# A change to a kernel

A Trainium2 kernel in raw Bass. Each change is traced through the code before it is run; then its result is given, and at the end why.

## The inputs

From the reference program:

~~~python
D_MODEL = 1024
BATCH = 1
SEQ = 256
DEPTH = 1
NSA_HEADS = 8
NSA_KV_GROUPS = 2
NSA_HPG = NSA_HEADS // NSA_KV_GROUPS
NSA_HEAD_DIM = 64
CMP_LEN = 32
CMP_STRIDE = 16
CMP_HIDDEN = 256
SEL_BLOCK = 64
SEL_TOP_N = 16
N_LOCAL_SEL = 2
WINDOW = 512
Q_BLOCK = 128
RET_HEADS = 4
RET_QK_DIM = 128
RET_V_DIM = 256
RET_CHUNK = 128
ROPE_BASE = 10000.0
REL_BUCKETS = 32
REL_MAX_DIST = 128
N_GROUPS = 4
EXPERTS_PER_GROUP = 8
N_EXPERTS = N_GROUPS * EXPERTS_PER_GROUP
EXPERT_TOP_K = 2
EXPERT_FF = 256
EPS = 1e-6
NSA_Q_W = NSA_HEADS * NSA_HEAD_DIM
NSA_KV_W = NSA_KV_GROUPS * NSA_HEAD_DIM
RET_QK_W = RET_HEADS * RET_QK_DIM
RET_V_W = RET_HEADS * RET_V_DIM
SPLITS = (NSA_Q_W, 6 * NSA_KV_W, 3 * NSA_HEADS, RET_QK_W, RET_QK_W, RET_V_W, RET_V_W, D_MODEL, D_MODEL)
IN_PROJ_W = NSA_Q_W + 6 * NSA_KV_W + 3 * NSA_HEADS + 2 * RET_QK_W + 2 * RET_V_W + 2 * D_MODEL
kernel_name = 'hybrid_nsa_retention_hmoe_block'
_drawn_inputs = setup_inputs
def setup_inputs(seed: int = 0) -> dict:
    key = jax.random.key(seed)
    ks = jax.random.split(key, 24)
    f32 = jnp.float32
    def nrm(k, shape, scale):
        return jax.random.normal(k, shape, f32) * scale
    D = D_MODEL
    return {
        'x': nrm(ks[0], (BATCH, SEQ, D), 1.0),
        'rel_bias': nrm(ks[1], (REL_BUCKETS, NSA_HEADS), 0.5),
        'norm_mix': 1.0 + nrm(ks[2], (DEPTH, D), 0.01),
        'w_in': nrm(ks[3], (DEPTH, D, IN_PROJ_W), D ** -0.5),
        'cmp_pos_k': nrm(ks[4], (DEPTH, CMP_LEN, NSA_HEAD_DIM), 0.1),
        'cmp_k_w1': nrm(ks[5], (DEPTH, CMP_LEN * NSA_HEAD_DIM, CMP_HIDDEN), (CMP_LEN * NSA_HEAD_DIM) ** -0.5),
        'cmp_k_w2': nrm(ks[6], (DEPTH, CMP_HIDDEN, NSA_HEAD_DIM), CMP_HIDDEN ** -0.5),
        'cmp_pos_v': nrm(ks[7], (DEPTH, CMP_LEN, NSA_HEAD_DIM), 0.1),
        'cmp_v_w1': nrm(ks[8], (DEPTH, CMP_LEN * NSA_HEAD_DIM, CMP_HIDDEN), (CMP_LEN * NSA_HEAD_DIM) ** -0.5),
        'cmp_v_w2': nrm(ks[9], (DEPTH, CMP_HIDDEN, NSA_HEAD_DIM), CMP_HIDDEN ** -0.5),
        'ret_norm': 1.0 + nrm(ks[10], (DEPTH, RET_V_W), 0.01),
        'w_nsa_up': nrm(ks[11], (DEPTH, NSA_Q_W, D), NSA_Q_W ** -0.5),
        'w_ret_up': nrm(ks[12], (DEPTH, RET_V_W, D), RET_V_W ** -0.5),
        'w_out': nrm(ks[13], (DEPTH, D, D), D ** -0.5),
        'norm_ffn': 1.0 + nrm(ks[14], (DEPTH, D), 0.01),
        'w_router_group': nrm(ks[15], (DEPTH, D, N_GROUPS), D ** -0.5),
        'b_router_group': nrm(ks[16], (DEPTH, N_GROUPS), 0.01),
        'w_router_expert': nrm(ks[17], (DEPTH, D, N_EXPERTS), D ** -0.5),
        'b_router_expert': nrm(ks[18], (DEPTH, N_EXPERTS), 0.01),
        'moe_w_gate': nrm(ks[19], (DEPTH, N_EXPERTS, D, EXPERT_FF), D ** -0.5),
        'moe_w_up': nrm(ks[20], (DEPTH, N_EXPERTS, D, EXPERT_FF), D ** -0.5),
        'moe_w_down': nrm(ks[21], (DEPTH, N_EXPERTS, EXPERT_FF, D), EXPERT_FF ** -0.5),
        'norm_final': 1.0 + nrm(ks[22], (D,), 0.01),
    }
def setup_inputs(seed=0):
    import zlib
    import numpy as np
    out = dict(_drawn_inputs(seed))
    spreads = {}
    factors = {'norm_mix': 3.205,
     'cmp_pos_k': 23.311,
     'ret_norm': 37.26,
     'b_router_group': 40.152,
     'b_router_expert': 32.336,
     'norm_final': 180.055,
     'cmp_pos_v': 63.527,
     'norm_ffn': 8.0}
    for name, (base, spread) in spreads.items():
        noise = np.random.default_rng([zlib.crc32(name.encode()), seed]).standard_normal(out[name].shape)
        drawn = base * np.exp(spread * noise) if base else spread * noise
        out[name] = jnp.asarray(drawn.astype(out[name].dtype))
    for name, factor in factors.items():
        out[name] = (out[name] * factor).astype(out[name].dtype)
    return out
~~~

## The kernel

This version passes the check below. Parts that the changes do not touch are left out, as marked.

~~~python
from contextlib import ExitStack
import numpy as np
import concourse.bass as bass
from concourse import mybir
F32 = mybir.dt.float32
U32 = mybir.dt.uint32
ALU = mybir.AluOpType
ACT = mybir.ActivationFunctionType
AX = mybir.AxisListType.X
P = 128
D, S = 1024, 256
KT = D // P
TT = S // P
# ... lines 14 to 19 left out
RH, RQ, RV = 4, 128, 256
NG, EPG, NE, FF = 4, 8, 32, 256
EPS = 1e-6
C = 32
BE = P // C
NB = NE // BE
ROUNDS = S // C
# ... lines 27 to 29 left out
COLS = dict(q=0, kv=512, ga=1280, qr=1304, kr=1816, vr=2328, gr=3352, gate_a=4376, gate_r=5400)
# ... lines 31 to 41 left out
def shape_tables():
# ... lines 43 to 50 left out
    half = RQ // 2
    inv = (np.float32(10000.0) ** (-np.arange(half, dtype=np.float32) / np.float32(half))).astype(np.float32)
# ... lines 53 to 65 left out
    fold = np.tile(np.eye(C, dtype=np.float32), (P // C, 1))
    packed = np.concatenate([ident, mc, hm, io, rot, dec, tri, fold, io + np.float32(MEMBER)], 1)
    return dict(buckets=buckets, packed=np.ascontiguousarray(packed))
# ... lines 69 to 72 left out
C_ROT = C_IO + NE
# ... lines 74 to 76 left out
C_IOM = C_FOLD + C
C_END = C_IOM + C
# ... lines 79 to 89 left out
END_JOBS = [("urX", 3), ("urV", 4), ("urZ", 5), ("urW", 7), ("mT00", 2), ("mT01", 1), ("out0", 6), ("mT11", 0), ("out1", 5),
            ("mT10", 2), ("x2T00", 1), ("out2", 4), ("x2T01", 3), ("route0T", 2), ("route0", 0), ("out3", 1), ("x2T10", 2), ("out4", 3),
            ("pos0", 1), ("x2T11", 0), ("route1", 0), ("x2T12", 2), ("pos1", 2), ("counts", 2)]
PIECES = dict(out0=(0, 0, 512), out1=(0, 512, 1024), out2=(1, 0, 512), out3=(1, 512, 768), out4=(1, 768, 1024))
TURNED = dict(x2T00=("out0", 0, 4), x2T01=("out1", 4, 8), x2T10=("out2", 0, 4), x2T11=("out3", 4, 6), x2T12=("out4", 6, 8))
NTH = dict(vr=1, gr=2, ga=3, gb=4, un=5, ur=6)
BATCH_C = ["GU.c", "HT.c", "WT.c"]
# ... lines 97 to 103 stand in the diff
ROUND_N = [SEG_N["first"][b] + (NB - 1) * SEG_N["body"][b] + SEG_N["last"][b] for b in range(4)]
NBANK = 8
PLACE = {}
LAST_N = [0] * NBANK
_i = 0
for _job in JOBS:
    if isinstance(_job, tuple):
        _job, _b = _job
# ... lines 112 to 122 left out
DENSE = {b: (sum(list(BLOCK_COLS.values())[:i]), n) for i, (b, n) in enumerate(BLOCK_COLS.items())}
LAST_USE = dict(kv0="vs", kv1="vwg", q="qT1", qr="qr1", kr="kr1", w1k="hpk", w1v="hpv", vr0="vrW", vr1="vrW",
                gr0="grW", gr1="grW", ga0="gaW", ga1="gaW", gb0="gbW", gb1="gbW")
def build(nc, a, out):
    with ExitStack() as ctx:
        def sb(name, shape, dt=F32):
            return ctx.enter_context(nc.sbuf_tensor(name, shape, dt))
        def sem(name):
            return ctx.enter_context(nc.semaphore(name))
        bank = [ctx.enter_context(nc.psum_tensor(f"bank{i}", [P, 512], F32)) for i in range(NBANK)]
        full = [sem(f"full{i}") for i in range(NBANK)]
        emptied = [sem(f"emptied{i}") for i in range(NBANK)]
        def ps(job):
            return bank[PLACE[job][0]]
# ... lines 137 to 161 left out
        def early_small(rows, *shape):
# ... lines 163 to 166 left out
            return v.rearrange(f"p ({' '.join(names)}) -> p {' '.join(names)}", **dict(zip(names, shape)))
# ... lines 168 to 179 left out
        def small(*shape):
# ... lines 181 to 184 left out
            return v.rearrange(f"p ({' '.join(names)}) -> p {' '.join(names)}", **dict(zip(names, shape)))
# ... lines 186 to 210 left out
        late = sb("late", [P, 16])
# ... lines 212 to 223 left out
        nffn = cst[:, C_ROT:C_ROT + D]
# ... lines 225 to 230 left out
        fold = cst[:, C_FOLD:C_FOLD + C]
        iota = cst[:, C_IO:C_IO + NE]
        iota_member = cst[:, C_IOM:C_IOM + C]
# ... lines 234 to 254 left out
        o_sb = nsa[:, 1024:2048].rearrange("p (h n) -> p h n", h=2)
        m1 = cst[:, C_ROT + D:C_ROT + D + 512]
        hide = st[:, :].rearrange("p (f s) -> p f s", f=2)
        h2T = nsa[:, 0:1024].rearrange("p (k t) -> p k t", k=KT)
        xe = Tb[:, :].rearrange("p (t d) -> p t d", t=TT)
        final = pair_a[:, 0:2048].rearrange("p (t d) -> p t d", t=TT)
        squared = pair_a[:, 2048:4096].rearrange("p (t d) -> p t d", t=TT)
        xw = first_steps[:, :, 0:S]
        first_queries = first_steps[:, :, S:S + 512]
        x_squared = cst[:, C_ROT + D:C_ROT + D + 512]
# ... lines 265 to 275 left out
        s_brow, s_out, s_rep = sem("bias_rows_stored"), sem("out_stored"), sem("bias_table_repeated")
# ... lines 277 to 279 left out
        s_rs, s_rstd = sem("variance_ready"), sem("rstd_ready")
# ... lines 281 to 302 left out
        s_hch = sem("expert_vector_chain")
        s_P1, s_P6, s_P7 = sem("first_product"), sem("sixth_product"), sem("seventh_product")
        s_P1_kept, s_P6_read, s_P7_read = sem("first_product_kept"), sem("sixth_product_read"), sem("seventh_product_read")
        s_T1, s_T2, s_T3, s_T4 = (sem(f"weight_sum{i}") for i in range(1, 5))
        s_swished = sem("gate_quarter_swished")
        s_S, s_aS, s_rS = sem("h_sums"), sem("attention_sums"), sem("retention_sums")
        s_ga, s_gb = sem("attention_gate_tanh"), sem("retention_gate_tanh")
# ... lines 310 to 315 stand in the diff
                return pair_b[:, :]
            i = BLOCKS.index(block)
            return ring[:, (i % NSLOT) * SLOT:(i % NSLOT + 1) * SLOT]
        def loaded(block):
            if block == "out1":
                return s_out1, 16
            i = BLOCKS.index(block)
# ... lines 323 to 339 left out
        def weights_of(group):
            return dict(un=("upn",), ur=("upr0", "upr1")).get(group, (group + "0", group + "1"))
        def results(group):
# ... lines 343 to 345 left out
            return v[:, 0, 0:512], v[:, 0, 512:D], v[:, 1, 0:512], v[:, 1, 512:D]
# ... lines 347 to 352 left out
        GU = [b.rearrange("p (k j n) -> p k j n", k=2, j=BE)
              for b in (pair_a[:, :], slots[0], slots[1], slots[3], slots[2], pair_b[:, :], spare[:, :])]
        down_pairs = (pair_c[:, :], pair_d[:, :], nsa[:, 2048:6144], pair_e[:, :], pair_f[:, :])
        nf = cst[:, C_ROT:C_ROT + D]
        first_down = (nsa[:, 1024:2048], nf)
        extra_down = cst[:, C_ROT + D:C_ROT + 2 * D]
# ... lines 359 to 361 left out
        def down_home(i):
            return down_pairs[i // 2][:, i % 2 * 2 * D:(i % 2 + 1) * 2 * D]
        def down_half(i, h):
            return down_home(i)[:, h * D:(h + 1) * D]
# ... lines 366 to 381 left out
        def place(seg, job, r, b=0):
            i = SEG[seg].index(job)
            k = (i + SEG_BANK0[seg]) % 4
            base = LAST_N[k] + i // 4
            if seg != "first":
                base += SEG_N["first"][k]
            if seg == "last":
                base += (NB - 1) * SEG_N["body"][k]
            return k, r * ROUND_N[k] + b * SEG_N["body"][k] + base
        def step_full(*at):
            k, n = place(*at)
            return full[k], n + 1
        def step_out(*at):
            k, n = place(*at)
            return emptied[k], n + 1
        def piece_used(r, b, i):
            if i < PIECES_GU - 1:
                return s_used, (r * NB + b) * (PIECES_GU - 1) + i + 1
            return step_full("body", "GU.c", r, b)
# ... lines 401 to 404 left out
        def rounds(eng, body, name):
            left, ahead = body(0)
            more, over = f"{name}_more_rounds", f"{name}_rounds_over"
            eng.br_cond(left < 2, on_true=over, on_false=more).branch_hint(ahead)
            with nc.body(more, valid_engines=[eng.engine]):
                with eng.Fori(1, ROUNDS) as r:
                    with eng.If(r < left):
                        body(r)
# ... lines 413 to 415 left out
        def _(sp):
# ... lines 417 to 421 left out
            for i, ks in enumerate(FIRST):
# ... lines 423 to 425 left out
                w = slice(KT + ks[0] * (S + 512) if i else 0, KT + (ks[-1] + 1) * (S + 512))
# ... lines 427 to 440 left out
            def down_row(e, h=None):
# ... lines 442 to 445 left out
                at = e % 2 * 2 * D + (h or 0) * D
                return down_v[e // 2:e // 2 + 1].rearrange("e p n -> (e p) n")[:, at:at + (2 * D if h is None else D)]
            def first_gu(e):
                load_gu(e % NGU, e % BE, e - e % BE)
            def gu_half(e, k):
                w = slice(k * 2 * D, (k + 1) * 2 * D)
# ... lines 452 to 460 left out
            def round_dw(j, b):
# ... lines 462 to 466 left out
                first = j // 2
                row = down_v[first:NE // 2 - BE // 2 + first + 1][bass.ds(b * (BE // 2), 1)].rearrange("e p n -> (e p) n")
                sp.dma_start(down_home(j + BE), row[:, j % 2 * 2 * D:(j % 2 + 1) * 2 * D]).then_inc(s_dw_round[j], 16)
# ... lines 470 to 485 left out
            def vec(dst, src, s):
                sp.dma_start(dst, src.rearrange("(a n) -> a n", a=1).broadcast_to((P, D))).then_inc(s, 16)
# ... lines 488 to 531 left out
            def reload_dw(b):
                sp.wait_ge(*step_full("body", "O1.c", 0, b - 2))
# ... lines 534 to 542 left out
            def first_round():
# ... lines 544 to 548 left out
                for b in range(3, NB):
                    for j in range(BE - 1 if b == NB - 1 else BE):
                        reload_gu(b * BE + j)
                    if b == NB - 1:
                        e = NE - 1
                        sp.wait_ge(*piece_used(0, (e - NGU) // BE, (e - NGU) % BE))
                        home, source = GU[e % NGU].rearrange("p k j n -> p (k j n)"), expert(gate_up_v, BE - 1, NE - BE)
                        sp.dma_start(home[:, 0:2 * D], source[:, 0:2 * D]).then_inc(s_first_step, 16)
                        sp.dma_start(home[:, 2 * D:4 * D], source[:, 2 * D:4 * D]).then_inc(s_gu[e % NGU], 16)
                    reload_dw(b)
            def one_round(r):
# ... lines 560 to 566 stand in the diff
                    round_dw(j, 0)
                with sp.Fori(0, NB - 1) as b:
                    for j in range(BE):
                        sp.wait_ge(*piece_used(r, b, j))
                        load_gu(j, j, b * BE + BE)
                    sp.wait_ge(*step_full("body", "O1.c", r, b))
# ... lines 573 to 584 stand in the diff
            pool.memset(ones[:, :], 1.0).then_inc(s_ones, 1)
            pool.wait_ge(s_ms, 1)
            def rstd(n, col):
                pool.wait_ge(s_rs, n)
                pool.tensor_tensor(st[:, col + 32:col + 34], st[:, col:col + 2],
                                   late[:, 10:11].broadcast_to((P, 2)), ALU.pow).then_inc(s_rstd, 1)
            pool.memset(relb[:, :], 1.0).then_inc(s_relone, 1)
# ... lines 592 to 598 left out
            pool.tensor_tensor(route_fold, ident[:, ROUTE_ROWS[0]], ident[:, ROUTE_ROWS[1]], ALU.add).then_inc(s_fold, 1)
# ... lines 600 to 604 left out
            for i in range(2):
                for g in range(GROUPS):
                    win = X[:, i, g, :].rearrange("p (c u two) -> p u c two", u=8, two=2)
                    for hi in range(2):
                        ins = pool.tensor_tensor(Xb[:, i, 8 * hi:8 * hi + 8, g, 0:NCMP], win[:, :, hi:hi + NCMP, 0],
                                                 vecT[:, 24 + 16 * i + 8 * hi:32 + 16 * i + 8 * hi].unsqueeze(2).broadcast_to((P, 8, NCMP)), ALU.add)
# ... lines 611 to 619 left out
            link(pool.tensor_scalar(hid2[:, :], hid2[:, :], 0.044715, 1.0, ALU.mult, ALU.add))
            pool.tensor_tensor(hid2[:, :], hid2[:, :], hid[:, :], ALU.mult).then_inc(s_garg, 1)
            pool.wait_ge(s_th, 1)
            link(pool.tensor_scalar(hid2[:, :], hid2[:, :], 1.0, 1.0, ALU.mult, ALU.add))
            link(pool.tensor_tensor(hid2[:, :], hid2[:, :], hid[:, :], ALU.mult))
            for n in range(2):
                for g in range(GROUPS):
                    c0 = 64 + n * 32 + g * 16
                    ins = pool.tensor_copy(hidv[:, n, g * 64:(g + 1) * 64].rearrange("p (h c) -> p h c", h=4),
                                           hid2[:, c0:c0 + 16].unsqueeze(1).broadcast_to((P, 4, 16)))
# ... lines 630 to 632 left out
            def weighted(piece):
                t, c0, c1 = PIECES[piece]
                pool.wait_ge(*piece_ready(piece))
                pool.tensor_tensor(xe[:, t, c0:c1], x[:, t, c0:c1], nffn[:, c0:c1], ALU.mult).then_inc(s_xr, 1)
            def router_rstd(t):
                pool.wait_ge(s_rs, 6 + t)
                pool.tensor_tensor(st[:, 36 + t:37 + t], st[:, 4 + t:5 + t], late[:, 10:11], ALU.pow).then_inc(s_rstd, 1)
            pool.wait_ge(s_nffn, 16)
            weighted("out0")
            weighted("out1")
            router_rstd(0)
            weighted("out2")
            weighted("out3")
            weighted("out4")
            router_rstd(1)
            for t in range(TT):
                pool.wait_ge(s_rs, 8 + t)
                pool.tensor_tensor(late[:, 2 + t:3 + t], late[:, t:t + 1], late[:, 10:11], ALU.pow).then_inc(s_rstd, 1)
        @block.tensor
        def _(pe):
            def begin(job):
# ... lines 654 to 656 left out
                return bank[b]
# ... lines 658 to 662 left out
            def mm(o, l, r, s, e):
                return nc.tensor.matmul(o, l, r, start=s, stop=e)
            def features(job, block, c0s, n=512):
                o = begin(job)
                pe.wait_ge(*loaded(block))
                for i, c0 in enumerate(c0s):
                    for k in range(KT):
                        if job == "kvcT" and i == 0 and k % 2 == 0:
                            pe.wait_ge(s_h, k // 2 + 1)
                        ins = mm(o[:, i * S:(i + 1) * S], cols(block, n)[:, k, c0:c0 + P], hT[:, k, :], k == 0, k == KT - 1)
                done(job, ins)
            def tokens(job, block, ts, c0, w, n=512, h=hT):
                o = begin(job)
                pe.wait_ge(*loaded(block))
                for i, t in enumerate(ts):
                    for k in range(KT):
                        ins = mm(o[:, i * w:(i + 1) * w], h[:, k, t * P:(t + 1) * P], cols(block, n)[:, k, c0:c0 + w],
                                 k == 0, k == KT - 1)
                done(job, ins)
            def product(o, l, r, first=True, last=True, ks=None):
                n = l.shape[1]
                for k in ks or range(n):
                    ins = nc.tensor.matmul(o, l[:, k, :], r[:, k, :], start=first and k == 0, stop=last and k == n - 1, skip_group_check=True)
                return ins
            def transposes(job, srcs):
                o = begin(job)
                for i, s in enumerate(srcs):
                    ins = nc.tensor.transpose(o[:, i * P:(i + 1) * P], s, ident)
                done(job, ins)
            def scores(t, pr):
# ... lines 693 to 695 left out
                for b in range(2):
                    for i in range(2):
                        rows = slice(i * HD, (i + 1) * HD)
                        ins = mm(os[i][:, b * S:b * S + w], qT[rows, pr, t * P:(t + 1) * P],
# ... lines 700 to 1058 left out
            o2 = begin("out2")
# ... lines 1060 to 1067 left out
            o3 = begin("out3")
# ... lines 1069 to 1072 left out
            o4 = begin("out4")
# ... lines 1074 to 1084 left out
            def add(q, l, r, s, e, w=512):
                return nc.tensor.matmul(bank[4 + q][:, 0:w], l, r, start=s, stop=e, skip_group_check=True)
            def steps(seg, r, b, weights):
                def start(job):
                    k, n = place(seg, job, r, b)
                    pe.wait_ge(emptied[k], n)
                    return bank[k]
                def end(job, ins):
                    ins.then_inc(full[place(seg, job, r, b)[0]], 1)
                def out(job):
                    pe.wait_ge(*step_out(seg, job, r, b))
# ... lines 1096 to 1101 left out
                def gather_part(n, t, h, o):
                    ins = gather_steps(t, o, 4 * h, 4 * h + 4)
                    if t == 1:
                        ins.then_inc(full[place("body", f"G{h}.n", 0)[0]], 1)
                def gather(n):
                    g0 = start("G0.n")
# ... lines 1108 to 1111 left out
                    f0 = start("F0.n")
                    gather_steps(0, f0, 0, 2)
                    if isinstance(r, int):
                        g1 = start("G1.n")
# ... lines 1116 to 1120 left out
                    end("F0.n", gather_steps(1, f0, 0, 2))
                    end("G0.n", gather_steps(1, g0, 2, 4))
                    if not isinstance(r, int):
                        out("F0.n")
                        gather_rest(n)
                def gather_rest(n):
                    o = bank[place("first", "G1.n", r)[0]]
                    if not isinstance(r, int):
                        start("G1.n")
# ... lines 1130 to 1136 left out
                def weight_transposes(n):
# ... lines 1138 to 1141 left out
                    end(f"WT.c", ins)
                def gate_up():
                    o = start("GU.c")
                    for i in range(PIECES_GU):
                        w, _, wait, _ = weights[i]
                        halved = seg == "last" and isinstance(r, int) and i == PIECES_GU - 1
                        if not halved:
                            pe.wait_ge(*wait)
                        first = seg == "body" and isinstance(b, int) and b == 0
                        if first and i == 0:
                            pe.wait_ge(*step_out("first", "F0.n", r))
                        elif first and i == 1:
                            pe.wait_ge(*step_out("first", "G0.n", r))
                        elif i % 2 == 0:
                            if first:
                                gather_rest(n)
                                counts()
                            pe.wait_ge(*step_out("body", f"G{i // 2}.n", r, (NB - 1 if seg == "last" else b) - 1))
                        for k in range(2):
                            if halved:
                                pe.wait_ge(*(wait if k else (s_first_step, 16)))
                            for j in range(BE):
                                ins = mm(o[j * C:(j + 1) * C, :], hg[:, 2 * i + k, j * C:(j + 1) * C], w[:, k, j, :],
                                         i == 0 and k == 0, i == PIECES_GU - 1 and k == 1)
                            if first and i == 0 and k == 0:
# ... lines 1167 to 1169 left out
                    end("GU.c", ins)
                def turn_hidden():
# ... lines 1172 to 1175 left out
                    end("HT.c", ins)
                def down(h):
                    o = start(f"O{h}.c")
                    for j in range(BE):
                        pe.wait_ge(*weights[j][3][h])
                    for f in range(2):
                        for j in range(BE):
                            ins = mm(o[j * C:(j + 1) * C, :], hide[:, f, j * C:(j + 1) * C],
                                     weights[j][1][h][:, f, :], f == 0, f == 1)
                    end(f"O{h}.c", ins)
                def combine(h):
                    out(f"O{h}.c")
                    for t in range(TT):
                        ins = add(2 * t + h, selWT[:, t * P:(t + 1) * P], o_sb[:, h, :], False, False)
                n = r * NB + (NB - 1 if seg == "last" else b)
                if seg == "first":
                    gather(n)
                    return
                if seg == "last":
                    pe.wait_ge(s_nf, 16)
                    for h in range(2):
                        o = start(f"NF{h}.c")
                        end(f"NF{h}.c", mm(o[:, :], ones[0:1, :], nf[0:1, h * 512:(h + 1) * 512], True, True))
                gate_up()
                if seg == "body":
                    gather_half(n + 1, 0)
                turn_hidden()
                if seg == "body":
                    gather_half(n + 1, 1)
                weight_transposes(n)
                out("HT.c")
                if seg == "body":
                    down(0)
                    down(1)
                    out("WT.c")
# ... lines 1211 to 1231 stand in the diff
                    down_piece(q, 0, o)
                    down_piece(q, 1, o)
# ... lines 1234 to 1248 stand in the diff
                    for j in range(BE):
                        if isinstance(r, int):
                            e = b * BE + j
                            i = e % NGU
                            gu = e // NGU + 1 + extra_loads(i, e >= NGU)
                            downs, waits = zip(*[down_of(e, h) for h in range(2)])
                        else:
# ... lines 1256 to 1260 left out
                steps("first", r, 0, None)
                if isinstance(r, int):
                    for b in range(NB - 1):
                        steps("body", r, b, weights(b))
                    left = rounds_left(pe)
                    steps("last", r, 0, weights(NB - 1))
                    return left
                with pe.Fori(0, NB - 1) as b:
                    steps("body", r, b, weights(b))
                steps("last", r, 0, weights(NB - 1))
            rounds(pe, one_round, "tensor")
        @block.scalar
        def _(act):
# ... lines 1274 to 1278 left out
            def copy(job, dst, src, scale=1.0):
                freed(job, nc.scalar.activation(dst, src, ACT.Copy, scale=scale))
# ... lines 1281 to 1302 left out
            nc.scalar.activation(sg[:, :, :], vwin[:, :, P:P + 24], ACT.Tanh, scale=0.5).then_inc(s_sg, 1)
            act.wait_ge(s_ms, 2)
            for i, nm in enumerate(("cmp_k_w2", "cmp_v_w2")):
# ... lines 1306 to 1313 left out
            def exps(h):
                act.wait_ge(s_neg, h + 1)
                for t in range(TT):
                    for b in range(2):
                        p = prob[:, h % 4, b, t * P:(2 * t + 1) * P] if t == 0 else prob[:, h % 4, b, P:384]
                        ins = nc.scalar.activation(p, p, ACT.Exp, bias=mneg[:, t, h, b:b + 1],
                                                   accum_out=sums[:, t, h, b:b + 1])
# ... lines 1321 to 1327 left out
            def swish(t, n):
# ... lines 1329 to 1334 left out
                nc.scalar.activation(dst, src, ACT.Tanh, scale=0.5).then_inc(s_gt, 1)
# ... lines 1336 to 1357 left out
            nc.scalar.activation(hid2[:, :], hid2[:, :], ACT.Tanh, scale=0.7978845608028654).then_inc(s_th, 1)
# ... lines 1359 to 1362 left out
            for g in range(GROUPS):
                for r in range(2):
                    nc.scalar.activation(Kc[r * HD:(r + 1) * HD, g, r, :], o[r * HD:(r + 1) * HD, g * 16:(g + 1) * 16],
                                         ACT.Copy, scale=0.5).then_inc(s_ac, 1)
# ... lines 1367 to 1391 left out
            def gate_tanh(group, q):
                dst = {"ga": gate_a, "gb": gate_b}[group][:, q // 2, q % 2 * 512:q % 2 * 512 + 512]
                s = {"ga": s_ga, "gb": s_gb}[group]
                if q == 0:
                    ins = nc.scalar.activation(dst, take(f"{group}X")[:, :], ACT.Tanh, scale=0.5)
# ... lines 1397 to 1401 left out
                nc.scalar.activation(dst, results(group)[q], ACT.Tanh, scale=0.5).then_inc(s, 1)
# ... lines 1403 to 1426 left out
            def squares(i, piece):
                t, c0, c1 = PIECES[piece]
                act.wait_ge(*piece_ready(piece))
                if i > 0:
                    act.wait_ge(s_sq, i)
                nc.scalar.activation(x_squared[:, 0:c1 - c0], x[:, t, c0:c1], ACT.Square, scale=D ** -0.5,
                                     accum_out=st[:, 204 + i:205 + i]).then_inc(s_sq, 1)
# ... lines 1434 to 1440 left out
            def normed(t):
                act.wait_ge(s_rstd, 6 + t)
                act.wait_ge(s_xr, (2, 5)[t])
                nc.scalar.activation(xe[:, t, :], xe[:, t, :], ACT.Copy, scale=st[:, 36 + t:37 + t]).then_inc(s_xn, 1)
            def seed(q):
                act.wait_ge(*is_emptied(("out2", "out1", "out0", "urW")[q]))
                for piece, (t, c0, c1) in PIECES.items():
                    if (t, c0 // 512) == divmod(q, 2):
                        act.wait_ge(*piece_ready(piece))
                nc.scalar.activation(bank[4 + q][:, :], x[:, q // 2, (q % 2) * 512:(q % 2 + 1) * 512], ACT.Copy).then_inc(s_seed, 1)
            def exps_router(t):
                act.wait_ge(s_rm, 2 * t + 1)
                nc.scalar.activation(rt[:, t, 108:109], rt[:, t, 48:49], ACT.Copy, scale=-1.0).then_inc(s_ra, 1)
                act.wait_ge(s_ra, 2 * t + 1)
                nc.scalar.activation(rt[:, t, 110:114], rt[:, t, 40:44], ACT.Exp, bias=rt[:, t, 108:109],
                                     accum_out=rt[:, t, 109:110]).then_inc(s_re, 1)
                act.wait_ge(s_rm, 2 * t + 2)
                nc.scalar.activation(rt[:, t, 115:116], rt[:, t, 96:97], ACT.Copy, scale=-1.0).then_inc(s_ra, 1)
                act.wait_ge(s_ra, 2 * t + 2)
                nc.scalar.activation(rt[:, t, 106:107], rt[:, t, 97:98], ACT.Exp, bias=rt[:, t, 115:116]).then_inc(s_re, 1)
            squares(0, "out0")
            turned("x2T00")
            squares(1, "out1")
# ... lines 1464 to 1469 left out
            squares(2, "out2")
# ... lines 1471 to 1473 left out
            squares(3, "out3")
            turned("x2T11")
            exps_router(0)
            squares(4, "out4")
# ... lines 1478 to 1481 left out
            def steps(seg, r, b):
                def out_of(job, dst, src=slice(0, 512)):
                    k, _ = place(seg, job, r, b)
                    act.wait_ge(*step_full(seg, job, r, b))
                    nc.scalar.activation(dst, bank[k][:, src], ACT.Copy).then_inc(emptied[k], 1)
                def gathered():
                    out_of("G0.n", hg[:, 0:4, :].rearrange("p k s -> p (k s)"))
                def tanh():
                    act.wait_ge(*step_full(seg, "GU.c", r, b))
                    nc.scalar.activation(hid_e, bank[place(seg, "GU.c", r, b)[0]][:, 0:FF], ACT.Tanh, scale=0.5).then_inc(s_tanh, 1)
                if seg == "first":
                    out_of("F0.n", hg[:, 0:2, :].rearrange("p k s -> p (k s)"), slice(0, 2 * P))
                    return
                if seg == "body" and isinstance(b, int) and b == NB - 2:
                    act.wait_ge(*step_full("body", "O0.c", 0, NB - 3))
                    act.dma_start(nf[0:1, :], a["norm_final"].rearrange("(a n) -> a n", a=1)).then_inc(s_nf, 16)
                if seg == "last":
                    for h in range(2):
                        out_of(f"NF{h}.c", nf[:, h * 512:(h + 1) * 512])
                tanh()
                if seg == "body":
                    gathered()
                out_of("HT.c", hide.rearrange("p f s -> p (f s)"), slice(0, 2 * P))
                out_of("WT.c", selWT[:, :], slice(0, S))
                if seg == "body":
                    out_of("O0.c", o_sb[:, 0, :])
            def one_round(r):
                steps("first", r, 0)
                if isinstance(r, int):
                    for b in range(NB - 1):
                        steps("body", r, b)
                    left = rounds_left(act)
                    steps("last", r, 0)
                    return left
# ... lines 1516 to 1528 stand in the diff
                nc.scalar.activation(final[:, t, 0:512], final[:, t, 0:512], ACT.Copy, scale=late[:, 2 + t:3 + t]).then_inc(s_fq, 1)
            act.wait_ge(s_fq, TT)
            act.dma_start(out[0, P:2 * P, 0:512], final[:, 1, 0:512]).then_inc(s_out, 16)
        @block.vector
        def _(dve):
            chain = [0]
# ... lines 1535 to 1552 left out
            for t in range(TT):
                dve.wait_ge(s_x[t], 16)
                ins = V.tensor_tensor_reduce(gr[:, t, :], x[:, t, :], x[:, t, :], 1.0, 0.0, ALU.mult, ALU.add,
                                             st[:, 200 + t:201 + t])
            link(ins)
            tsc(st[:, 0:2], st[:, 200:202], 1.0 / D, EPS, ALU.mult, ALU.add).then_inc(s_rs, 1)
# ... lines 1559 to 1569 left out
            def rotate(nm, s, i, turns):
# ... lines 1571 to 1576 left out
                lo, hi = slice(0, 64), slice(64, P)
# ... lines 1578 to 1580 left out
                V.tensor_tensor(q, q, tmp, ALU.add).then_inc(s_rot, 1)
# ... lines 1582 to 1600 left out
            def left_sums(v, s, sums):
                a11, a12, a21, a22 = left(v)
                V.tensor_tensor(s[0], a21, a22, ALU.add).then_inc(sums, 1)
# ... lines 1604 to 1634 left out
            def fifth_product(group):
# ... lines 1636 to 1638 left out
                freed(f"{group}Z", V.tensor_tensor(c22, o[:, :], c21, ALU.add))
                o = take(f"{group}V")
                dve.wait_ge(*is_emptied(f"{group}Z"))
                freed(f"{group}V", V.tensor_tensor(c12, o[:, :], c22, ALU.add))
            def sixth_product(group):
# ... lines 1644 to 1646 left out
                V.tensor_tensor(c12, ps(f"{group}W")[:, :], c12, ALU.add).then_inc(s_P6_read, 1)
            def seventh_product(group):
                c22 = results(group)[3]
                dve.wait_ge(s_P7, NTH[group])
                V.tensor_tensor(c22, ps(f"{group}W")[:, :], c22, ALU.add).then_inc(s_P7_read, 1)
# ... lines 1652 to 1741 left out
            def swish(t, n):
# ... lines 1743 to 1748 left out
                else:
                    V.scalar_tensor_tensor(g, g, 1.0, y[:, t, n * 512:(n + 1) * 512], ALU.add, ALU.mult).then_inc(s_swished, 1)
# ... lines 1751 to 1772 left out
            def retained(t, hp):
# ... lines 1774 to 1781 left out
                tsc(st[:, 8 + 4 * i:10 + 4 * i], st[:, 120:124].rearrange("p (a b) -> p b a", b=2)[:, 1, :], EPS, None,
                    ALU.add, ALU.bypass).then_inc(s_rs, 1)
# ... lines 1784 to 1845 left out
            def merge(t, n):
                w = slice(n * 512, n * 512 + 512)
                V.tensor_tensor(gate_a[:, t, w], gate_a[:, t, w], gate_b[:, t, w], ALU.add).then_inc(s_mrg, 1)
# ... lines 1849 to 1883 left out
            def residual(piece):
                t, c0, c1 = PIECES[piece]
# ... lines 1886 to 1889 left out
            def partial_variance():
                dve.wait_ge(s_sq, 4)
                link(V.scalar_tensor_tensor(st[:, 200:201], st[:, 206:207], EPS, st[:, 207:208], ALU.add, ALU.add))
            def variance(t):
                dve.wait_ge(s_sq, (2, 5)[t])
                if t == 0:
                    ins = V.scalar_tensor_tensor(st[:, 4:5], st[:, 204:205], EPS, st[:, 205:206], ALU.add, ALU.add)
                else:
                    ins = V.tensor_tensor(st[:, 5:6], st[:, 200:201], st[:, 208:209], ALU.add)
                ins.then_inc(s_rs, 1)
            def places(t):
                o = take(f"pos{t}")
                V.tensor_tensor(selG[:, t, :, :], iota_member.unsqueeze(1).broadcast_to((P, BE, C)),
                                o[:, 0:BE].unsqueeze(2).broadcast_to((P, BE, C)), ALU.is_equal).then_inc(s_sel, 1)
                freed(f"pos{t}", tsc(posm[:, t, :], o[:, 0:NE], -MEMBER, None, ALU.add, ALU.bypass))
                dve.wait_ge(*is_emptied(f"pos{t}"))
            def batch_cols(v, t, c):
                return v[:, t, bass.ds(c * BE, BE)].unsqueeze(2).broadcast_to((P, BE, C))
            def chosen(m, t, c):
                V.tensor_tensor(selG[:, t, :, :], iota[:, 0:C].unsqueeze(1).broadcast_to((P, BE, C)),
                                batch_cols(posm, t, c), ALU.is_equal).then_inc(s_sel, 1)
            def router(t):
# ... lines 1912 to 1915 left out
                freed(f"route{t}", V.scalar_tensor_tensor(rt[:, t, 8:44], o[:, 0:NE + NG], st[:, 36 + t:37 + t], rbias[:, :], ALU.mult, ALU.add))
# ... lines 1917 to 1921 left out
                link(V.scalar_tensor_tensor(masked, rt[:, t, 60:64].unsqueeze(2).broadcast_to((P, NG, EPG)), NEG, le, ALU.mult, ALU.add))
# ... lines 1923 to 1928 left out
                V.tensor_tensor(comb1[:, t, :], onehot[:, t, 0, :], onehot[:, t, 1, :], ALU.add).then_inc(s_member, 1)
# ... lines 1930 to 1943 left out
            def count_rounds():
# ... lines 1945 to 1947 left out
                link(tsc(nround[:, 8:16], iota[:, 0:ROUNDS], -float(C), nround[:, 0:1], ALU.mult, ALU.add))
                link(tsc(nround[:, 8:16], nround[:, 8:16], 0.0, None, ALU.is_gt, ALU.bypass))
                link(V.tensor_reduce(nround[:, 1:2], nround[:, 8:16], AX, ALU.add))
                V.tensor_copy(nround_i[:, :], nround[:, 1:2]).then_inc(s_nr, 1)
            def routing_weights():
                dve.wait_ge(s_re, 4)
                link(tsc(rt[:, :, 107:108], rt[:, :, 106:107], 1.0, None, ALU.add, ALU.bypass))
# ... lines 1955 to 1961 left out
                for t in range(TT):
                    ins = V.scalar_tensor_tensor(comb[:, t, :], onehot[:, t, 1, :], rt[:, t, 121:122], comb[:, t, :], ALU.mult, ALU.add)
                link(ins)
            def steps(seg, r, b):
                n = r * NB + b
                def out_of(job, dst, src=slice(0, 512)):
                    k, _ = place(seg, job, r, b if seg == "body" else 0)
                    dve.wait_ge(*step_full(seg, job, r, b if seg == "body" else 0))
                    V.tensor_copy(dst, bank[k][:, src]).then_inc(emptied[k], 1)
                def gathered():
                    out_of("G1.n", hg[:, 4:8, :].rearrange("p k s -> p (k s)"))
                def hidden():
                    dve.wait_ge(s_tanh, n + 1)
                    k, _ = place(seg, "GU.c", r, b if seg == "body" else 0)
                    V.scalar_tensor_tensor(hid_e, hid_e, 1.0, bank[k][:, 0:FF], ALU.add, ALU.mult).then_inc(s_hch, 1)
                    dve.wait_ge(s_hch, n + 1)
                    V.tensor_tensor(hid_e, hid_e, bank[k][:, FF:2 * FF], ALU.mult).then_inc(emptied[k], 1)
# ... lines 1979 to 1986 left out
                if seg == "first":
                    if not isinstance(r, int):
                        V.tensor_scalar(posm[:, :, :], posm[:, :, :], -float(C), None, ALU.add, ALU.bypass).then_inc(s_shift, 1)
# ... lines 1990 to 1992 left out
                    out_of("G0.n", hg[:, 2:4, :].rearrange("p k s -> p (k s)"), slice(0, 2 * P))
# ... lines 1994 to 2000 left out
                if seg == "body":
                    dve.wait_ge(s_w, n + 1)
                    select(b + 1)
                hidden()
                if seg == "body":
                    gathered()
                    dve.wait_ge(*step_full(seg, "WT.c", r, b))
                    select_weights(n + 1, b + 1)
                    out_of("O1.c", o_sb[:, 1, :])
# ... lines 2010 to 2017 stand in the diff
                    for b in range(NB - 1):
                        steps("body", r, b)
                    left = rounds_left(dve)
                    steps("last", r, NB - 1)
                    return left
# ... lines 2023 to 2046 stand in the diff
def expert_rows(gate, up, down):
    def by_row(w):
        return w[0].reshape(NB, BE, KT // 2, 2, P, FF).transpose(0, 2, 4, 3, 1, 5)
    gate_up = np.stack([by_row(gate), by_row(up)], 5).reshape(NE, P, 2 * KT * FF)
    halves = down[0].reshape(NE, FF // P, P, 2, D // 2).transpose(0, 3, 2, 1, 4).reshape(NE, 2, P, D)
    last = down[0][NE - BE:].reshape(BE, FF // P, P, 2, 2, 256).transpose(4, 1, 3, 2, 0, 5)
    halves[NE - BE:] = last.reshape(BE, 2, P, D)
    pairs = halves.reshape(NE // 2, 2, 2, P, D).transpose(0, 3, 1, 2, 4).reshape(NE // 2, P, 4 * D)
    pairs[0] = np.concatenate([halves[0].reshape(-1), halves[1].transpose(1, 0, 2).reshape(-1)]).reshape(P, 4 * D)
    return dict(moe_gate_up=gate_up, moe_down=pairs)
def columns(x, w_qr, norm_mix, norm_ffn, ret_norm, pos_k, pos_v):
# ... lines 2058 to 2062 left out
    return dict(first_steps=steps, vec_cols=np.concatenate(rows, 0).T)
W_IN = dict(kv0=(512, 1024), kv1=(1024, 1304), q=(0, 512), qr=(1304, 1816), kr=(1816, 2328), vr0=(2328, 2840), vr1=(2840, 3352),
            gr0=(3352, 3864), gr1=(3864, 4376), ga0=(4376, 4888), ga1=(4888, 5400), gb0=(5400, 5912), gb1=(5912, 6424))
def dense_rows(w_in, w1k, w1v, nsa_up, ret_up, w_out):
    whole = dict(w1k=(w1k, 0, 16), w1v=(w1v, 0, 16), upn=(nsa_up, 0, 4), upr0=(ret_up, 0, 4), upr1=(ret_up, 4, 8))
    made = []
    for b in DENSE:
        if b in W_IN:
            w, k0, k1, c0, c1 = w_in, 0, KT, *W_IN[b]
        elif b in ("out0", "out1"):
            c0 = 512 * int(b[3])
            w, k0, k1, c1 = w_out, 0, KT, c0 + 512
        else:
            w, k0, k1 = whole[b]
            c0, c1 = 0, w.shape[2]
        if b == "out1":
            made.append(w[0][:, c0:c1].reshape(KT, P, 2, 256).transpose(1, 2, 0, 3).reshape(P, -1))
            continue
        made.append(w[0][k0 * P:k1 * P, c0:c1].reshape(k1 - k0, P, c1 - c0).transpose(1, 0, 2).reshape(P, -1))
    return dict(dense=np.concatenate(made, 1))
def kernel(**inputs):
# ... lines 2084 to 2089 left out
    w_qr = inputs["w_in"][0][:, slice(*W_IN["qr"])]
    tables.update(columns(inputs["x"], w_qr, *(inputs[n] for n in ("norm_mix", "norm_ffn", "ret_norm", "cmp_pos_k", "cmp_pos_v"))))
# ... lines 2092 to 2096 left out
    out = nc.dram_tensor("out_0", (1, S, D), F32, kind="ExternalOutput").ap()
# ... lines 2098 to 2100 left out
~~~

## The check

Each version is built for the chip and then run in the instruction-level simulator with its race detector on. The run must end, and the outputs must be finite and agree with the reference within bounds. A version can fail by a data race, a semaphore race, a deadlock, NaN or inf, wrong values, a read of memory that it has not written, or a refusal by the build. The simulator fills memory that was never written with NaN and refuses most reads of bytes that still belong to an earlier tile.

## Change 1, to the kernel above

~~~diff
--- before.py
+++ after.py
@@ -97,7 +97,8 @@
 PIECES_GU = KT // 2
 ROUTE_ROWS = (slice(0, NG + NE), slice(64, 64 + NG + NE))
 FINAL_C = ["NF0.c", "NF1.c"]
-SUMMED = ((0, 0), (1, 0), (0, 1), (1, 1))
+SUMMED = [(t, half, columns, part) for half, columns, part in ((0, slice(0, 512), 4), (1, slice(0, 256), 6), (1, slice(256, 512), 11))
+          for t in range(2)]
 SEG = dict(first=["G0.n", "F0.n", "G1.n"], body=BATCH_C + ["G0.n", "O0.c", "G1.n", "O1.c"], last=FINAL_C + BATCH_C + [f"O{q}.c" for q in range(4)])
 SEG_BANK0 = dict(first=len(BATCH_C) % 4, body=0, last=0)
 SEG_N = {s: [sum((i + SEG_BANK0[s]) % 4 == b for i in range(len(js))) for b in range(4)] for s, js in SEG.items()}
@@ -310,6 +311,7 @@
         s_member = sem("members_added")
         s_half_used = sem("first_step_of_first_piece_used")
         s_M, s_seed, s_sum, s_fsq = sem("membership_ready"), sem("sums_seeded"), sem("sums_complete"), sem("final_squares")
+        s_part, s_piece, s_pcopy = sem("mean_squares_but_last_piece"), sem("last_down_first_columns"), sem("last_down_first_columns_copied")
         s_xnf, s_fin, s_fq = sem("final_weighted"), sem("right_half_ready"), sem("left_half_ready")
         def slot(block):
             if block == "out1":
@@ -560,7 +562,7 @@
                 if isinstance(r, int):
                     first_round()
                     return rounds_left(sp)
-                sp.wait_ge(*step_full("last", "O3.c", r - 1))
+                sp.wait_ge(*step_out("last", "O3.c", r - 1))
                 for j in range(BE):
                     load_gu(j, j, 0)
                 for j in range(BE):
@@ -573,12 +575,15 @@
                     for j in range(BE):
                         round_dw(j, b + 1)
             rounds(sp, one_round, "sync")
+            sp.wait_ge(s_fin, 1)
+            sp.dma_start(out[0, 0:P, 512:768], final[:, 0, 512:768]).then_inc(s_out, 16)
             sp.wait_ge(s_fq, 1)
             sp.dma_start(out[0, 0:P, 0:512], final[:, 0, 0:512]).then_inc(s_out, 16)
-            for t in range(TT):
-                sp.wait_ge(s_fin, t + 1)
-                sp.dma_start(out[0, t * P:(t + 1) * P, 512:D], final[:, t, 512:D]).then_inc(s_out, 16)
-            sp.wait_ge(s_out, 64)
+            sp.wait_ge(s_fin, 2)
+            sp.dma_start(out[0, 0:P, 768:D], final[:, 0, 768:D]).then_inc(s_out, 16)
+            sp.wait_ge(s_fin, 3)
+            sp.dma_start(out[0, P:2 * P, 512:D], final[:, 1, 512:D]).then_inc(s_out, 16)
+            sp.wait_ge(s_out, 80)
         @block.gpsimd
         def _(pool):
             pool.memset(late[:, 10:11], -0.5).then_inc(s_ms, 1)
@@ -1211,21 +1216,22 @@
                     combine(0)
                     combine(1)
                     return
-                def final_sums(q, ts=range(TT)):
-                    w = slice(q % 2 * 256, q % 2 * 256 + 256)
-                    out(f"O{q}.c")
-                    for t in ts:
+                def final_sums(q, c0=0, c1=256):
+                    w = slice(q % 2 * 256 + c0, q % 2 * 256 + c1)
+                    for t in range(TT):
                         ins = nc.tensor.matmul(bank[4 + 2 * t + q // 2][:, w], selWT[:, t * P:(t + 1) * P], o_sb[:, q // 2, w],
                                                start=False, stop=True, skip_group_check=True)
-                        if q % 2:
+                        if q and c1 == 256:
                             ins.then_inc(s_sum, 1)
-                def down_piece(q, f, o):
+                def down_piece(q, f, o, c0=0, c1=256):
                     homes, waits = weights[2 * (q % 2) + f][1], weights[2 * (q % 2) + f][3]
                     pe.wait_ge(*waits[q // 2])
                     w = homes[q // 2].rearrange("p k n -> p (k n)").rearrange("p (j n) -> p j n", j=BE)
                     for j in range(BE):
-                        ins = mm(o[j * C:(j + 1) * C, 0:256], hide[:, f, j * C:(j + 1) * C], w[:, j, :], f == 0, f == 1)
-                    if f == 1:
+                        ins = mm(o[j * C:(j + 1) * C, c0:c1], hide[:, f, j * C:(j + 1) * C], w[:, j, c0:c1], f == 0, f == 1 and c1 == 256)
+                    if c1 < 256:
+                        ins.then_inc(s_piece, 1)
+                    elif f == 1:
                         end(f"O{q}.c", ins)
                 def down_quarter(q):
                     o = start(f"O{q}.c")
@@ -1234,15 +1240,23 @@
                 down_quarter(0)
                 down_quarter(1)
                 out("WT.c")
+                out("O0.c")
                 final_sums(0)
+                o2 = start("O2.c")
+                down_piece(2, 0, o2)
+                out("O1.c")
                 final_sums(1)
-                down_quarter(2)
+                down_piece(2, 1, o2)
                 o3 = start("O3.c")
                 down_piece(3, 0, o3)
-                final_sums(2, (0,))
-                down_piece(3, 1, o3)
-                final_sums(2, (1,))
-                final_sums(3)
+                out("O2.c")
+                final_sums(2)
+                down_piece(3, 1, o3, 0, 128)
+                down_piece(3, 1, o3, 128, 256)
+                pe.wait_ge(s_pcopy, r + 1)
+                final_sums(3, 0, 128)
+                out("O3.c")
+                final_sums(3, 128, 256)
             def one_round(r):
                 def weights(b):
                     ws = []
@@ -1516,13 +1530,13 @@
                 with act.Fori(0, NB - 1) as b:
                     steps("body", r, b)
                 steps("last", r, 0)
-                act.wait_ge(s_sum, r * 4 + 4)
+                act.wait_ge(s_sum, r * 6 + 6)
                 nc.scalar.activation(late[:, 9:10], ident[:, 0:1], ACT.Copy)
             rounds(act, one_round, "scalar")
-            for i, (t, h) in enumerate(SUMMED):
+            for i, (t, h, w, part) in enumerate(SUMMED):
                 act.wait_ge(s_sum, i + 1)
-                nc.scalar.activation(squared[:, t, h * 512:(h + 1) * 512], bank[4 + 2 * t + h][:, :], ACT.Square, scale=D ** -0.5,
-                                     accum_out=late[:, 4 + 2 * t + h:5 + 2 * t + h]).then_inc(s_fsq, 1)
+                nc.scalar.activation(squared[:, t, h * 512 + w.start:h * 512 + w.stop], bank[4 + 2 * t + h][:, w], ACT.Square, scale=D ** -0.5,
+                                     accum_out=late[:, part + t:part + t + 1]).then_inc(s_fsq, 1)
             for t in range(TT):
                 act.wait_ge(s_xnf, t + 1)
                 act.wait_ge(s_rstd, 8 + t)
@@ -2010,8 +2024,14 @@
                 else:
                     for h in range(2):
                         dve.wait_ge(*step_out(seg, f"NF{h}.c", r, 0))
-                    for q in range(4):
+                    for q in range(3):
                         out_of(f"O{q}.c", o_sb[:, q // 2, q % 2 * 256:q % 2 * 256 + 256], slice(0, 256))
+                    for t in range(TT):
+                        dve.wait_ge(s_sum, r * 6 + t + 1)
+                        V.tensor_tensor(final[:, t, 0:512], bank[4 + 2 * t][:, :], nf[:, 0:512], ALU.mult).then_inc(s_xnf, 1)
+                    dve.wait_ge(s_piece, r + 1)
+                    V.tensor_copy(o_sb[:, 1, 256:384], bank[place(seg, "O3.c", r, 0)[0]][:, 0:128]).then_inc(s_pcopy, 1)
+                    out_of("O3.c", o_sb[:, 1, 384:512], slice(128, 256))
             def one_round(r):
                 steps("first", r, 0)
                 if isinstance(r, int):
@@ -2023,24 +2043,18 @@
                 with dve.Fori(0, NB - 1) as b:
                     steps("body", r, b)
                 steps("last", r, NB - 1)
-                dve.wait_ge(s_sum, r * 4 + 4)
+                dve.wait_ge(s_sum, r * 6 + 6)
                 V.memset(late[:, 8:9], 0.0)
             rounds(dve, one_round, "vector")
-            def weighted(t, h):
-                w = slice(h * 512, (h + 1) * 512)
-                return V.tensor_tensor(final[:, t, w], bank[4 + 2 * t + h][:, :], nf[:, w], ALU.mult)
-            def mean_square(t):
-                V.scalar_tensor_tensor(late[:, t:t + 1], late[:, 4 + 2 * t:5 + 2 * t], EPS, late[:, 5 + 2 * t:6 + 2 * t],
-                                       ALU.add, ALU.add).then_inc(s_rs, 1)
+            dve.wait_ge(s_fsq, 4)
+            V.scalar_tensor_tensor(late[:, 13:15], late[:, 4:6], EPS, late[:, 6:8], ALU.add, ALU.add).then_inc(s_part, 1)
+            dve.wait_ge(s_part, 1)
             for t in range(TT):
-                dve.wait_ge(s_fsq, t + 1)
-                weighted(t, 0).then_inc(s_xnf, 1)
-            for t in range(TT):
-                dve.wait_ge(s_fsq, 3 + t)
-                mean_square(t)
-            for t in range(TT):
+                dve.wait_ge(s_fsq, 5 + t)
+                V.tensor_tensor(late[:, t:t + 1], late[:, 13 + t:14 + t], late[:, 11 + t:12 + t], ALU.add).then_inc(s_rs, 1)
+            for t, c0, c1 in ((0, 512, 768), (0, 768, D), (1, 512, D)):
                 dve.wait_ge(s_rstd, 8 + t)
-                V.scalar_tensor_tensor(final[:, t, 512:D], bank[5 + 2 * t][:, :], late[:, 2 + t:3 + t], nf[:, 512:D],
+                V.scalar_tensor_tensor(final[:, t, c0:c1], bank[5 + 2 * t][:, c0 - 512:c1 - 512], late[:, 2 + t:3 + t], nf[:, c0:c1],
                                        ALU.mult, ALU.mult).then_inc(s_fin, 1)
 _INS = ["x", "rel_bias", "cmp_k_w2", "cmp_v_w2", "norm_ffn", "w_router_group", "b_router_group",
         "w_router_expert", "b_router_expert", "norm_final"]
~~~

### Trace

1. Hunks in order.
- `SUMMED` grows from 4 entries to 6: (t, half, columns, `late` part), parts 4, 6, 11.
- Three semaphores are added: `s_part`, `s_piece`, `s_pcopy`.
- The SP round reload now waits on `step_out` rather than `step_full` of O3.
- The SP output stores are reordered and split; the final count goes from 64 to 80.
- PE: `final_sums` and `down_piece` take column ranges, and the last segment is reordered around `out(...)`; banks 0 to 7 are touched.
- ACT: six squares over part-banks, and a wait of `r * 6 + 6`.
- DVE last segment: weighted products move into the round, and O3 is copied in two parts.
- DVE tail: partial mean squares in `late[:, 11:15]`, and three final products.

2. Banks of the "last" segment. `last` is NF0, NF1, GU, HT, WT, O0, O1, O2, O3 with `SEG_BANK0` 0, so the banks are 0,1,2,3,0,1,2,3,0. O3 is bank 0. The running sums are banks 4 to 7: `bank[4 + 2 * t + q // 2]`.

3. `s_sum` count. `if q and c1 == 256` gives q=0 none, q=1 two, q=2 two, q=3 none for (0,128) and two for (128,256). That is 6 per round, matching `r * 6 + 6`. ACT's order (0,h0), (1,h0), (0,h1 low), (1,h1 low), (0,h1 high), (1,h1 high) matches the increments one for one.

4. Does the PE/DVE order deadlock? PE: O0, O1, out(WT), out(O0), sums 0, start O2 (bank 3), first half of O2, out(O1), sums 1, second half of O2, O3 first half (bank 0, emptied by WT's copy), out(O2), sums 2, O3 pieces, wait `s_pcopy`, out(O3). DVE: copies O0, O1, O2, then waits `r * 6 + 1` and `+ 2`, both issued by PE in sums 1 before PE needs anything later from DVE, then `s_piece`, `s_pcopy`, then `out_of("O3.c")`. `full` of O3 rises with the 128:256 piece, which needs nothing from DVE. In round 0, `s_piece` 1 and `s_pcopy` 1; in round 1, 2 and 2. The chain ends.

5. `late` columns: 16 wide. 4,5 and 6,7 are the first four squares, 11,12 the last two, 13,14 the partial, 10 the exponent, 8 and 9 round ends. `late[:, 13:15]` waits for `s_fsq` 4 and its reader waits for `s_part` 1, so the DVE read-after-write is guarded. `late[:, t:t + 1]` waits for `5 + t`. The sum with EPS added once is the full mean square.

6. Stores. `s_fin` reaches 1, 2, 3 after columns 512:768 and 768:1024 of t=0, then 512:1024 of t=1. SP issues four stores and ACT one: 5 × 16 = 80. Every output column is covered once.

7. Is `final` safe inside rounds? It is `pair_a[:, 0:2048]`, the same bytes as `GU[0]`. The next round's load into `GU[0]` now waits for O3 emptied, and DVE's final products sit before that copy on a FIFO engine. PE's last read of `GU[0]` precedes `s_sum`. In a later round `s_xnf` is already 2, but ACT also waits for `s_rstd`, which follows DVE's tail. Values come out right there.

8. Do two engines touch banks 4 and 6 together? DVE: `dve.wait_ge(s_sum, r * 6 + t + 1)` then a read of `bank[4 + 2 * t][:, :]`. ACT in the tail after round 0: `act.wait_ge(s_sum, i + 1)` then the Square reads `bank[4 + 2 * t + h][:, w]`. For i=0, t=0 both are released by the same increment, `s_sum` = 1, on bank 4, all 128 partitions. The old code had `dve.wait_ge(s_fsq, t + 1)` before `weighted(t, 0)`; since `final` and `squared` are different columns of `pair_a`, that wait served only to keep the two bank readers apart. It is gone, and no other printed wait replaces it when there is one round. The Trainium skill's PSUM page says any two engines on the same bank and quadrant collide, reads against reads included, with wrong data. With a second round, ACT waits for `r * 6 + 6`, which lies behind DVE's reads, so that pair would be ordered.

9. Does ACT read banks 5 and 7 while PE writes them? After sums 2, `s_sum` is 4 and ACT squares `bank[5][:, 0:256]` and `bank[7][:, 0:256]`. PE goes on to `final_sums(3, 0, 128)`, writing columns 256:384 of those same banks, after waiting on `s_pcopy`, a DVE event. Nothing on PE waits for `s_fsq`. The columns are disjoint, so a byte-wise check sees no overlap, yet the bank and quadrants are the same. In the old order each square waited until its whole bank was complete.

10. Bank 0 during the split of O3. `down_piece(3, 1, o3, 0, 128)` increments `s_piece`, whereupon DVE runs `V.tensor_copy(o_sb[:, 1, 256:384], bank[...][:, 0:128])`. PE has no wait before `down_piece(3, 1, o3, 128, 256)`, unless that weight wait blocks it, and the same wait was already met by the first piece. So PE writes columns 128:256 of bank 0 over all four quadrants (`o[j * C:(j + 1) * C, ...]`, j=0..3) while DVE reads columns 0:128. This happens in every round, the first included, and needs no particular routing. `pe.wait_ge(s_pcopy, r + 1)` comes only after the second piece. The skill's rule is to guard by bank and quadrant, not by address.

11. Accumulation at that split. The f=0 matmuls start over 0:256 of each quadrant; both f=1 pieces have start false and disjoint columns, so each adds onto set bits. Values are right apart from the collision. `stop` stays false on the first piece, and DVE reads it before the group's stop; a synchronised read mid-group is allowed by the hardware, and how the builder treats it is not printed.

12. Operand legality: DVE takes one PSUM input and SBUF operands in the new products; ACT writes to SBUF with an accumulator into `late`. `o_sb` and `nf` are written before use: `nf` by NF0/NF1, with `step_out` waits ahead of the weighted products. The total number of semaphores cannot be formed from the lines present.

13. Weighing. Counts, values and termination hold. Bank 0 is shared by a PE write and a DVE read with nothing ordering them in every round, and it is reached unless an earlier pair fires; the bank 4/6 read pair and the bank 5/7 write/read pair join it in a one-round run. In time, the bank 4 pair would be met first with one round. What could save the version is a detector that compares bytes only, since no pair overlaps in written bytes. The removed `s_fsq` wait suggests the passing kernel was kept clear of bank sharing. The forecast is a PSUM bank conflict.

Verdict before the run: it fails with a data race (chance of passing: 30 in 100).

### Result

The version failed with a data race.

~~~text
PsumBankConflict: PSUM bank conflict (core 0): DVE READ(bank4) and the earlier Activation READ(bank4) both use PSUM bank 4, partitions 0-31, and nothing orders them: the earlier instruction is Activation instruction #182 and engine DVE is only synchronized with Activation instructions through #181.
Prior Instruction I-3050 : ACT Activation wait:S[sums_complete]>=1 out=[dt.float32@hT_and_y_set+2048:[[4096, 128], [1, 512]], dt.float32@late_set+4:[[16, 128], [1, 1]]] in=[dt.float32@bank4_set:[[512, 128], [1, 512]], 0, 0.03125, 0] func=ActivationFunctionType.Square  update:S[final_squares]++1
Current Instruction I-3870 : DVE TensorTensor wait:S[sums_complete]>=1 out=[dt.float32@hT_and_y_set:[[4096, 128], [1, 512]]] in=[dt.float32@bank4_set:[[512, 128], [1, 512]], dt.float32@cst_set+200:[[2252, 128], [1, 512]]] op=AluOpType.mult  update:S[final_weighted]++1
~~~

## Trying a fix

Step 8 found it: DVE I-3870, the first weighted product, and Activation I-3050, the first square, both follow `s_sum` 1 on bank 4. ACT must wait for `s_xnf`; DVE cannot await tail squares inside rounds. Steps 9 and 10 name the same slip on banks 5, 7 and 0.

~~~diff
--- before.py
+++ after.py
@@ -1253,6 +1253,6 @@
                 final_sums(2)
                 down_piece(3, 1, o3, 0, 128)
+                pe.wait_ge(s_pcopy, r + 1)
                 down_piece(3, 1, o3, 128, 256)
-                pe.wait_ge(s_pcopy, r + 1)
                 final_sums(3, 0, 128)
                 out("O3.c")
@@ -1535,5 +1535,6 @@
             rounds(act, one_round, "scalar")
             for i, (t, h, w, part) in enumerate(SUMMED):
-                act.wait_ge(s_sum, i + 1)
+                act.wait_ge(s_sum, 5 + t if h else i + 1)
+                act.wait_ge(s_xnf, t + 1)
                 nc.scalar.activation(squared[:, t, h * 512 + w.start:h * 512 + w.stop], bank[4 + 2 * t + h][:, w], ACT.Square, scale=D ** -0.5,
                                      accum_out=late[:, part + t:part + t + 1]).then_inc(s_fsq, 1)
~~~

ACT now squares banks 4 and 6 behind DVE's products, and banks 5 and 7 behind PE's last writes at counts 5 and 6. PE resumes bank 0 only after the first copy. DVE needs no tail event for these, so no cycle appears, and no count changes. The remaining risk is the copy taken from an accumulation group whose `stop` is still false, or a conflict in left-out lines. Chance of passing: 80 in 100.

The patched version stopped with an error in the simulator.

~~~text
RuntimeError: Attempt to read from psum tensor bank0 but that data is in the middle of an accumulation group. 
~~~

### A second try, on top of the first

The bank 4 conflict is gone from the report; the first patch did not touch the open group that now shows. The message names a read of bank0 in the middle of an accumulation group; the reader is not named. Bank 0 holds O3. `down_piece(3, 0, o3)` starts 0:256, and the f=1 piece for 0:128 passes `f == 1 and c1 == 256`, so `stop` is false when `s_piece` releases DVE's copy of 0:128. The split of O3 in the change set this off. The first columns need a closed group before that copy, and the others need their own group after `s_pcopy`. Running f=0 and f=1 for each column range supplies both. A late start clears bits, not the data. `s_piece` must then rise only for f=1, or it would count twice.

~~~diff
--- before.py
+++ after.py
@@ -1229,6 +1229,6 @@
                     w = homes[q // 2].rearrange("p k n -> p (k n)").rearrange("p (j n) -> p j n", j=BE)
                     for j in range(BE):
-                        ins = mm(o[j * C:(j + 1) * C, c0:c1], hide[:, f, j * C:(j + 1) * C], w[:, j, c0:c1], f == 0, f == 1 and c1 == 256)
-                    if c1 < 256:
+                        ins = mm(o[j * C:(j + 1) * C, c0:c1], hide[:, f, j * C:(j + 1) * C], w[:, j, c0:c1], f == 0, f == 1)
+                    if f == 1 and c1 < 256:
                         ins.then_inc(s_piece, 1)
                     elif f == 1:
@@ -1249,9 +1249,10 @@
                 down_piece(2, 1, o2)
                 o3 = start("O3.c")
-                down_piece(3, 0, o3)
+                down_piece(3, 0, o3, 0, 128)
                 out("O2.c")
                 final_sums(2)
                 down_piece(3, 1, o3, 0, 128)
                 pe.wait_ge(s_pcopy, r + 1)
+                down_piece(3, 0, o3, 128, 256)
                 down_piece(3, 1, o3, 128, 256)
                 final_sums(3, 0, 128)
~~~

Each range of O3 is now a group that starts at f=0 and stops at f=1, and DVE copies 0:128 between the two groups, with PE held by `s_pcopy`. `s_piece` still rises once a round and `full` of O3 once. The sums in banks 4 to 7 already use `skip_group_check=True`. What remains is a bank pair or reload in left-out lines that the two earlier stops hid. Chance of passing: 86 in 100.

The patched version passed the check.

The run confirms that the closed group for 0:128 ends the refusal, and the check reports no further conflict; it was not run on a chip. It cures both faults. No run tested the moves on banks 5, 7 and 0 alone. Given up are the early squares of banks 5 and 7, and the overlap of the bank 0 copy with the last columns. "ACT must wait for `s_xnf`" is too strong: squares moved into the round could go first. "did not touch the open group": it held the closing piece behind the copy.

## Why change 1 failed

In the passing kernel the product stood in the tail behind `dve.wait_ge(s_fsq, t + 1)`. Moving it into the round dropped that wait.

The message and the skill's PSUM page state the deciding rule: two engines on one bank and quadrant must be ordered, and the page includes reads against reads. It measured ScalarE-read with VectorE-read raising the error, with colliding readers mostly getting wrong data. A chip would be harmed whenever the two reads overlap.

The second message gives another rule: for matmuls without `skip_group_check=True`, the simulator refuses a read of PSUM data whose accumulation group is still open, even when semaphores order the read. The PSUM page says that the hardware allows a synchronised read of a partial sum, so this second stop is a refusal by the check and not a collision. Before the change O3 was copied by `out_of`, which waits for its `full` count, and that rose with the matmul that closed the group.

The trace in hindsight. Step 8 decided it. Three side statements are false. Step 1: "six squares over part-banks"; the first two squares take columns 0:512, the whole of banks 4 and 6. Step 1 again: "partial mean squares in `late[:, 11:15]`"; the partials are written to `late[:, 13:15]`, while columns 11 and 12 hold ACT's last squares. Step 7: "the same bytes as `GU[0]`"; `final` is columns 0:2048 of that 4096-column buffer. The result settles step 13's doubt: read against read on one bank is refused. No message reported the pairs of steps 9 and 10, but the code supports both, and the patched version orders both: the squares of banks 5 and 7 wait for `s_sum` 5 and 6, and PE waits for `s_pcopy` before it writes bank 0 again. Step 11 left open how a read before the group's stop is treated; the second message answers that it is refused, and the patched version closes a group for 0:128 first. Step 12's semaphore total rested on left-out lines.

To carry over. When a PSUM read moves earlier, list the waits it leaves behind and check that some wait still orders it against every access by another engine, even a read, to the same bank and quadrant. For this simulator, check also that the accumulation group it reads is already closed, unless its matmuls set `skip_group_check=True`.
